# A change to a kernel

A Trainium2 kernel in raw Bass. Each change is traced through the code before it is run; then its result is given, and at the end why.

## The inputs

From the reference program:

~~~python
D_MODEL = 1024
BATCH = 1
SEQ = 256
DEPTH = 2
MIX_WIDTH = D_MODEL
HEAD_DIM = 64
ATTN_WIDTH = D_MODEL // 2
N_Q_HEADS = ATTN_WIDTH // HEAD_DIM
N_KV_HEADS = N_Q_HEADS // 4
KV_WIDTH = N_KV_HEADS * HEAD_DIM
WINDOW = 128
BLOCK = 128
ROPE_THETA = 500000.0
ROPE_DIM = HEAD_DIM // 4
CONV_WIDTH = D_MODEL // 4
CONV_K = 3
POOL_WIDTH = D_MODEL // 4
POOL_WINDOWS = (2, 4, 8, 16)
POOL_GROUP = POOL_WIDTH // len(POOL_WINDOWS)
IN_WIDTH = ATTN_WIDTH + 2 * KV_WIDTH + 3 * CONV_WIDTH + POOL_WIDTH
IN_SPLITS = (ATTN_WIDTH,
             ATTN_WIDTH + KV_WIDTH,
             ATTN_WIDTH + 2 * KV_WIDTH,
             ATTN_WIDTH + 2 * KV_WIDTH + CONV_WIDTH,
             ATTN_WIDTH + 2 * KV_WIDTH + 2 * CONV_WIDTH,
             ATTN_WIDTH + 2 * KV_WIDTH + 3 * CONV_WIDTH)
PEER_HEADS = 8
PEER_NKEYS = 128
PEER_EXPERTS = PEER_NKEYS * PEER_NKEYS
PEER_QDIM = 256
PEER_TOPK = 16
PEER_CHUNK = 128
EPS = 1e-6
MASK_VALUE = -1e30
DEPTH_2 = 1
MIX_WIDTH_2 = D_MODEL
def setup_inputs(seed=0):
    out = dict(first_inputs(seed))
    for name, value in second_inputs(seed + 1).items():
        if name != "x":
            out[name + "_2"] = value
    return out
def setup_inputs(seed=0):
    import zlib
    import numpy as np
    out = dict(_drawn_inputs(seed))
    spreads = {}
    factors = {'norm1_g': 3.465,
     'norm2_g': 3.67,
     'q_norm_g': 8.0,
     'k_norm_g': 8.0,
     'attn_sink': 8.0,
     'mix_norm_w_2': 2.824,
     's5_lambda_re_2': 64.0,
     's5_lambda_im_2': 37.752,
     's5_log_dt_2': 38.032,
     's5_b_re_2': 52.384,
     's5_b_im_2': 52.056,
     's5_c_re_2': 54.224,
     's5_c_im_2': 52.008,
     'ssd_conv_b_2': 6.32,
     'ssd_d_2': 168.807,
     'ssd_norm_w_2': 4.289,
     'xa_norm_w_2': 8.0,
     'mem_norm_w_2': 8.0,
     'ffn_norm_w_2': 4.759,
     'ffn_conv_b_2': 33.946,
     'final_norm_w_2': 21.977}
    for name, (base, spread) in spreads.items():
        noise = np.random.default_rng([zlib.crc32(name.encode()), seed]).standard_normal(out[name].shape)
        drawn = base * np.exp(spread * noise) if base else spread * noise
        out[name] = __import__('jax').numpy.asarray(drawn.astype(out[name].dtype))
    for name, factor in factors.items():
        out[name] = (out[name] * factor).astype(out[name].dtype)
    return out
~~~

## The kernel

This version passes the check below. Parts that the changes do not touch are left out, as marked.

~~~python
import math
from contextlib import ExitStack
import concourse.bass as bass
from concourse import mybir
ALU = mybir.AluOpType
ACT = mybir.ActivationFunctionType
F32 = mybir.dt.float32
F32R = mybir.dt.float32r
I32 = mybir.dt.int32
U32 = mybir.dt.uint32
AX_X = mybir.AxisListType.X
P = 128
T = 256
TT = T // P
D = 1024
KD = D // P
DEPTH = 2
EPS = 1e-6
NEG = -1e30
SLOTS = 8
HIGHS = 4
U_PARAMS, N_PARAMS = 0, 2
U_ADA, N_ADA = 2, 16
U_IN, N_IN = 18, 14
U_ADB, N_ADB = 32, 32
U_OUT, N_OUT = 64, 8
U_WQ, N_WQ = 72, 16
U_EXP, N_EXP = 88, 256
PER_LAYER = U_EXP + N_EXP
# ... lines 30 to 39 left out
L_N1, L_N2, L_BADA, L_QG, L_KG, L_CONV, L_PSC, L_SINK = 0, 8, 16, 64, 65, 66, 72, 74
L_COLS = 90
# ... lines 42 to 47 left out
W_CW, W_CB, W_SN, W_SD, W_UD = _cols(56), _cols(14), _cols(6), _cols(6), _cols(2)
W_FW, W_FB = _cols(66), _cols(22)
W_LR, W_LI, W_DT = _cols(8), _cols(8), _cols(8)
W_DTB, W_ALOG = _cols(12), _cols(12)
W_COLS = _at
_at = 0
C_ID, C_ONE, C_BLK, C_ROT, C_TRI, C_CAUS = (_cols(128) for _ in range(6))
# ... lines 55 to 60 stand in the diff
    if i < 2 * AHEAD:
        return i if i < 2 else 2 * i - 2 - i % 2
    if i < 4 * AHEAD - 2:
        return 4 * ((i - 2 * AHEAD) // 2) + 4 + i % 2
    return i
def layer_stream(layer):
    first = layer * PER_LAYER
    parts = [("params", U_PARAMS, N_PARAMS), ("ada", U_ADA, N_ADA), ("in", U_IN, N_IN),
             ("adb", U_ADB, N_ADB - HOISTED), ("out", U_OUT, N_OUT), ("wq", U_WQ, N_WQ)]
# ... lines 70 to 77 stand in the diff
def hoisted_units(layer):
    own = [(layer * PER_LAYER + U_ADB + i, 16 + i) for i in range(N_ADB - HOISTED, N_ADB)]
    after = (layer + 1) * PER_LAYER
    rest = [(after + U_ADA + i, i) for i in range(N_ADA)] + [(after + U_ADB + i, 16 + i) for i in range(N_ADB - HOISTED)]
    return own + rest if layer + 1 < DEPTH else own
PLACES = [layer_stream(layer) for layer in range(DEPTH)]
STREAM = [u for units, _ in PLACES for u in units] + list(range(BASE2, UNITS))
STARTS = [sum(len(units) for units, _ in PLACES[:n]) for n in range(DEPTH + 1)]
# ... lines 86 to 88 left out
    def mark(self, ins, name):
        self.n[name] = self.n.get(name, 0) + 1
        ins.then_inc(self.sems(name), 1)
# ... lines 92 to 94 left out
    def wait(self, name, value):
        self.eng.wait_ge(self.sems(name), value)
def program(nc, wstream, consts, mixconst, crow, xT, memT, pos, vec2, s5b, s5c, wglu, wdt, out):
    ctx = ExitStack()
    with ctx:
        def sb(name, shape, dt=F32):
            return ctx.enter_context(nc.sbuf_tensor(name, shape, dt))
        def two(name, shape):
            at = -(-nc.sbuf_base // 32) * 32
# ... lines 104 to 107 left out
        def rounded(at, *shape):
            return nc.alloc_sbuf_tensor_at(f"part_at_{at}", [P, *shape], F32R, offset=arena_at + 4 * at)[:, :, :]
        RING, RING_LO = two("ring", [P, SLOTS, D])
        H, H_LO = two("normed", [P, KD, T])
        WK, WK_LO = two("work", [P, 2, D])
        HOT = nc.alloc_sbuf_tensor_at("one_hots", [P, HIGHS, D], F32, offset=-(-nc.sbuf_base // 32) * 32)
        RING_HI = sb("ring_hi", [P, HIGHS, D], F32R)
        H32 = WK[:, :, :].rearrange("p a (k t) -> p (a k) t", t=T)
        STAGE = HOT[:, HIGHS - 1, :].rearrange("p (s c) -> p s c", s=2)
        H_HI = sb("normed_hi", [P, KD, T], F32R)
        X = sb("residual", [P, KD, T])
        CST = sb("consts_sb", [P, C_COLS])
        LV = sb("layer_vectors", [P, L_COLS])
        PK = sb("pool_and_keys", [P, 512])
        MOD = sb("modulation", [P, 48])
# ... lines 123 to 128 stand in the diff
        CROW_KEPT = nc.dram_tensor("c_row_kept", (P, D), F32, kind="Internal").ap()
        RAW = [PK[:, 0:512], RS[:, 0:2, :].rearrange("p a t -> p (a t)"), J[:, 0:2, :].rearrange("p a t -> p (a t)")]
        loaded = [ctx.enter_context(nc.semaphore(f"loaded{i}")) for i in range(SLOTS)]
        units_used = ctx.enter_context(nc.semaphore("units_used"))
        pool_of = [ctx.enter_context(nc.semaphore(f"stage{i}")) for i in range(120)]
        named = {}
        def S(name):
            if name not in named:
                named[name] = pool_of[len(named)]
            return named[name]
# ... lines 139 to 144 left out
        def col(t, c):
            return t[:, c:c + 1]
        ident = CST[:, C_ID:C_ID + P]
        ones = CST[:, C_ONE:C_ONE + P]
        blk64 = CST[:, C_BLK:C_BLK + P]
        rot = CST[:, C_ROT:C_ROT + P]
# ... lines 151 to 155 left out
        class Arena:
# ... lines 157 to 172 left out
            def split(self, *shape):
# ... lines 174 to 177 left out
        def stream(sp, base, u0, u1):
            for n in range(base + u0, base + u1):
                sp.wait_ge(units_used, n - (SLOTS - 1))
                sp.dma_start(RING[:, n % SLOTS, :], wstream[STREAM[n]]).then_inc(loaded[n % SLOTS], 16)
        def arrived(eng, base, u):
            eng.wait_ge(loaded[u % SLOTS], base * (16 // SLOTS) + 16 * (u // SLOTS + 1))
        def used(base, u):
            return base + (u + 1)
        class Tiles:
            def __init__(self):
                self.n = 0
            def bank(self, pe):
                return self.bank_after(pe, "bank_emptied")
            def bank_after(self, pe, emptied):
                if self.n >= 4:
                    pe.wait_ge(S(emptied), self.n - 3)
                self.n += 1
                return 2 + (self.n - 1) % 4
            def linear(self, pe, base, u0, n, hi, lo, s0):
                for i in range(n):
                    b = self.bank(pe)
                    pe.wait_ge(S("split"), s0 + i + 1)
                    unit_product(pe, PS[:, b, 0:T], u0 + i, hi, lo).then_inc(units_used, 1)
        def parts_of(u):
            return RING_HI[:, u % HIGHS, :], RING_LO[:, u % SLOTS, :]
        def unit_product(pe, dst, u, hi, lo):
            w_hi, w_lo = parts_of(u)
            for k in range(KD):
                o = slice(k * P, (k + 1) * P)
                pe.matmul(dst, w_hi[:, o], hi[:, k, :], start=(k == 0), stop=False)
                pe.matmul(dst, w_hi[:, o], lo[:, k, :], start=False, stop=False)
                mm = pe.matmul(dst, w_lo[:, o], hi[:, k, :], start=False, stop=(k == KD - 1))
            return mm
# ... lines 211 to 219 left out
        def split_high(act, base, u, fresh):
            arrived(act.eng, base, u)
            if not fresh:
                act.eng.wait_ge(units_used, base + (u - HIGHS + 1))
# ... lines 224 to 228 left out
        def operand_high(act, hi, full, n, ready, name):
            for k in range(n):
                act.wait(ready, k + 1)
# ... lines 232 to 236 left out
        class Drain:
            def __init__(self, eng):
                self.eng, self.n = eng, 0
            def __call__(self):
                self.n += 1
                return 2 + (self.n - 1) % 4
        def norm_squares(act, src, sq, name):
            act(nc.scalar.activation(sq, src, ACT.Square), name + "_squares")
        def norm_sum(pe, sq, n, name, bank=1):
# ... lines 246 to 249 left out
        def norm_inverse(v, width, name, bank=1):
# ... lines 251 to 284 left out
        with nc.Block() as block:
            @block.sync
            def _(sp):
                sp.dma_start(CST[:, :], consts).then_inc(S("inputs"), 16)
                sp.dma_start(X[:, :, :], xT).then_inc(S("inputs"), 16)
                sp.dma_start(posi, pos).then_inc(S("inputs"), 16)
                for u in range(SLOTS):
                    sp.dma_start(RING[:, u, :], wstream[STREAM[u]]).then_inc(loaded[u], 16)
# ... lines 293 to 298 stand in the diff
                reduce_angle(v, red, ang, tmp)
                quarter_turn(v, red2, red, tmp)
            @block.scalar
            def _(sc):
                act = Steps(sc, S)
                act.wait("angle", 10)
                act(sc.activation(COSSIN[:, 0, :], red2, ACT.Sin), "tables")
                act(sc.activation(COSSIN[:, 1, :], red, ACT.Sin), "tables")
        end_of_block()
        at = {}
        for layer in range(DEPTH):
            base = STARTS[layer]
            place = PLACES[layer][1]
            S_ADA, S_IN, S_ADB, S_OUT, S_WQ, S_EXP = (place[n] for n in ("ada", "in", "adb", "out", "wq", "exp"))
            S_END = S_EXP + N_EXP
            a = Arena()
            CROW = a(D)
            MASK = a(512)
# ... lines 317 to 323 stand in the diff
            VP = a(2, 2, P)
            CU = a(2, T + 2)
            CY = a(2, T)
# ... lines 327 to 343 stand in the diff
                def _(pool):
                    pool.memset(VP, 0.0).then_inc(S("cleared"), 1)
                    pool.memset(CU, 0.0).then_inc(S("cleared"), 1)
                    pool.memset(PU, 0.0).then_inc(S("cleared"), 1)
                @block.tensor
                def _(pe):
# ... lines 350 to 408 stand in the diff
                    arrived(sc, base, 0)
                    sc.activation(LV[:, :], RING[:, 0, 0:L_COLS], ACT.Copy).then_inc(units_used, 1)
                    arrived(sc, base, 1)
                    sc.activation(PK[:, :], RING[:, 1, 0:512], ACT.Copy).then_inc(units_used, 1)
                    norm_squares(act, X[:, :, :], SQ, "n1")
                    norm_root(act, "n1")
                    if layer == 0:
                        act.wait("c_row", 16)
                        act(sc.activation(CROW, CROW, ACT.Silu), "c_act")
# ... lines 418 to 447 stand in the diff
                def _(dve):
                    v = Steps(dve, S)
                    dve.wait_ge(units_used, base + N_PARAMS)
# ... lines 451 to 469 stand in the diff
                    for i in range(HIGHS):
# ... lines 471 to 517 stand in the diff
                        v(dve.tensor_scalar(CY[:, i, :], CU[:, i, 0:T], w[0], None, ALU.mult), "conv")
# ... lines 519 to 525 stand in the diff
                        hi = T + 16 - lo
                        v(dve.tensor_tensor(dst[:, :, lo:hi], src[:, :, lo - m:hi - m], src[:, :, lo + n:hi + n],
                                            ALU.add), "pool")
                    for g, src in enumerate((P2, P4, P8, P16)):
# ... lines 530 to 575 stand in the diff
            Q = a(16, T)
            KS = a(32, P)
            V16 = a(32, 16)
            I16 = a(32, 16, dt=U32)
# ... lines 580 to 594 left out
            with nc.Block() as block:
                @block.sync
                def _(sp):
                    stream(sp, base, S_WQ + SLOTS, S_EXP)
                    def spill(p):
                        sp.wait_ge(S("ahead_gelu"), p + 1)
                        sp.dma_start(SPILL[layer, p], STAGE[:, p % 2, :]).then_inc(S(f"spilled{p % 2}"), 16)
# ... lines 602 to 606 left out
                    for q in range(2):
                        sp.wait_ge(S(f"spilled{q}"), 16 * (AHEAD // 2))
                @block.tensor
                def _(pe):
# ... lines 611 to 613 left out
                    def keys(h):
# ... lines 615 to 617 left out
                        for m in range(4):
                            tt, half = m // 2, m % 2
# ... lines 620 to 622 left out
                    for h in range(8):
                        for i in (2 * h, 2 * h + 1):
                            b = tiles.bank_after(pe, "q_copied")
                            pe.wait_ge(S("split"), i + 1)
                            unit_product(pe, PS[:, b, 0:T], S_WQ + i, H_HI, H_LO).then_inc(units_used, 1)
# ... lines 628 to 631 left out
                    def ahead():
                        for p in range(AHEAD):
                            if p >= 2:
                                pe.wait_ge(S("ahead_gelu"), p - 1)
                            for e in range(2):
                                u = S_EXP + 2 * p + e
                                arrived(pe, base, u)
                                for k in range(KD):
# ... lines 640 to 642 left out
                                    if k == KD - 1:
                                        mm.then_inc(units_used, 1)
                                    yield
                    first = ahead()
# ... lines 647 to 667 left out
                def _(sc):
# ... lines 669 to 674 left out
                    nxt = Drain(sc)
# ... lines 676 to 679 left out
                    for i in range(N_WQ):
                        sc.wait_ge(units_used, used(base, S_WQ + i))
# ... lines 682 to 688 left out
                    def ahead_gelu(p):
                        sc.wait_ge(units_used, used(base, S_EXP + 2 * p + 1))
# ... lines 691 to 792 left out
            with nc.Block() as block:
# ... lines 794 to 799 left out
                def _(sp):
                    def reload(p):
                        if p >= 3:
                            sp.wait_ge(S("weighted"), p - 2)
# ... lines 804 to 894 left out
                def _(dve):
                    def low(i, r):
                        dve.wait_ge(S("high"), r * SLOTS + (i + 1 - V0))
                        dve.tensor_tensor(RING_LO[:, i % SLOTS, :], RING[:, i % SLOTS, :],
                                          RING_HI[:, i % HIGHS, :].bitcast(F32), ALU.subtract).then_inc(S("split"), 1)
# ... lines 900 to 966 left out
        base = STARTS[DEPTH]
# ... lines 968 to 977 left out
        there, a.at = a.at, here
        SYQ = a(6, T)
        mix_at = a.at
        MIX = a(8, T)
        a.at = max(a.at, there)
# ... lines 983 to 988 left out
        there, a.at = a.at, here
        SQ = a(KD, T)
        a.at = there
# ... lines 992 to 1005 left out
        MIX_LO = rounded(mix_at, 8, T)
        with nc.Block() as block:
# ... lines 1008 to 1079 left out
                pe.wait_ge(S("bank_emptied"), tiles.n)
# ... lines 1081 to 1105 left out
            def _(sc):
# ... lines 1107 to 1121 left out
                nxt = Drain(sc)
# ... lines 1123 to 1144 left out
                for i in range(14):
                    act.wait("convolved", i + 1)
                    act.mark(sc.activation(XC[:, i, :], XC[:, i, :], ACT.Silu,
                                           bias=V2[:, W_CB + i:W_CB + i + 1]), "xbc")
# ... lines 1149 to 1165 left out
            def _(dve):
# ... lines 1167 to 1242 left out
                nxt = Drain(dve)
# ... lines 1244 to 1275 left out
                v(dve.tensor_copy(LAST, PS[:, b, 24:48].rearrange("p (a b) -> p a b", a=2)), "bank_emptied")
# ... lines 1277 to 1301 left out
                    v(dve.tensor_copy(CB[:, g, :], PS[:, nxt(), 0:384]), "bank_emptied")
# ... lines 1303 to 1341 left out
                v.mark(dve.tensor_copy(MIX_HI2[:, 2:8, :], MIX[:, 2:8, :]), "mix_low")
# ... lines 1343 to 1357 left out
                    v.mark(dve.tensor_tensor(X[:, i, :], PS[:, nxt(), 0:T], X[:, i, :], ALU.add), "bank_emptied")
# ... lines 1359 to 1361 left out
        a.at = keep
        MEM = a(8, T)
        MN, MN_LO, MN_HI = a.split(8, T)
        SQ, SQ2 = a(8, T), a(8, T)
# ... lines 1366 to 1369 left out
        MX, NMX, SUM = a(8), a(8), a(8)
        PTX = a(4, 2, T)
        with nc.Block() as block:
# ... lines 1373 to 1425 left out
            def _(sc):
# ... lines 1427 to 1436 left out
                nxt = Drain(sc)
# ... lines 1438 to 1448 left out
                for h in range(4):
                    act.wait("maxed", h + 1)
                    for qt in range(TT):
                        i = 2 * h + qt
                        act.mark(sc.activation(EX[:, i, :], PS[:, h % 2, qt * T:(qt + 1) * T], ACT.Exp,
                                               bias=NMX[:, i:i + 1], scale=1.0 / 16, accum_out=SUM[:, i:i + 1]), "exps")
# ... lines 1455 to 1460 left out
            def _(dve):
# ... lines 1462 to 1483 left out
                nxt = Drain(dve)
# ... lines 1485 to 1488 left out
                    v(dve.tensor_copy(PTX[:, h, :, :].rearrange("p a b -> p (a b)"), PS[:, nxt(), :]), "bank_emptied")
                for c in range(8):
                    v.wait("attended", c + 1)
                    v(dve.tensor_copy(OX[:, c, :], PS[:, nxt(), 0:T]), "bank_emptied")
# ... lines 1493 to 1497 left out
                    v.mark(dve.tensor_tensor(X[:, i, :], PS[:, nxt(), 0:T], X[:, i, :], ALU.add), "bank_emptied")
# ... lines 1499 to 1501 left out
        a.at = keep
        SQ = a(KD, T)
# ... lines 1504 to 1506 left out
        with nc.Block() as block:
# ... lines 1508 to 1543 left out
            def _(sc):
# ... lines 1545 to 1551 left out
                for f in range(N_FF):
# ... lines 1553 to 1557 left out
                    act(sc.activation(CV[:, f % 2, :], CV[:, f % 2, :], ACT.Silu,
                                      bias=V2[:, W_FB + f:W_FB + f + 1]), "silu")
# ... lines 1560 to 1622 left out
    for qt in range(TT):
# ... lines 1624 to 1634 left out
def kernel(**inputs):
# ... lines 1636 to 1647 left out
    for l in range(DEPTH):
# ... lines 1649 to 1653 left out
        pv[:, L_QG] = np.tile(g["q_norm_g"][l], 2)
# ... lines 1655 to 1664 left out
        ada = g["w_ada"][l].T.reshape(N_ADA + N_ADB, P, D)
# ... lines 1666 to 1699 left out
    for at, name in ((W_MIX, "mix_norm_w_2"), (W_XA, "xa_norm_w_2"), (W_MEM, "mem_norm_w_2"),
                     (W_FFN, "ffn_norm_w_2"), (W_SN, "ssd_norm_w_2"), (W_CB, "ssd_conv_b_2"),
                     (W_UD, "s5_d_2"), (W_FB, "ffn_conv_b_2")):
# ... lines 1703 to 1739 left out
~~~

## The check

Each version is built for the chip and then run in the instruction-level simulator with its race detector on. The run must end, and the outputs must be finite and agree with the reference within bounds. A version can fail by a data race, a semaphore race, a deadlock, NaN or inf, wrong values, a read of memory that it has not written, or a refusal by the build. The simulator fills memory that was never written with NaN and refuses most reads of bytes that still belong to an earlier tile.

## Change 1, to the kernel above

~~~diff
--- before.py
+++ after.py
@@ -55,6 +55,7 @@
 C_IOTA, C_I16, C_INV = _cols(128), _cols(16), _cols(1)
 C_COLS = _at
 C_MASK, C_CNT = 0, 512
+IN_ORDER = (4, 0, 1, 2, 3) + tuple(range(5, N_IN))
 HOISTED = 8
 HOIST_AT = 14
 def expert_unit(i):
@@ -70,8 +71,9 @@
     units, place = [], {}
     for name, u, n in parts:
         place[name] = len(units)
-        if layer == 0 or name not in ("ada", "adb"):
-            units += range(first + u, first + u + n)
+        order = IN_ORDER if name == "in" else range(n)
+        if name != "adb" and (layer == 0 or name != "ada"):
+            units += [first + u + i for i in order]
     place["exp"] = len(units)
     units += [first + U_EXP + expert_unit(i) for i in range(N_EXP)]
     return units, place
@@ -123,6 +125,7 @@
         S1G = sb("scale_gain", [P, 16])
         RS = sb("rstd", [P, 3, T])
         COSSIN = sb("rope", [P, 2, T])
+        EPS_COL = sb("eps", [P, 1])[:, :]
         J = sb("routes", [P, 3, T])
         PS = ctx.enter_context(nc.psum_tensor("banks", [P, 8, 512], F32))
         SPILL = nc.dram_tensor("spill", (DEPTH, AHEAD, P, 512), F32, kind="Internal").ap()
@@ -293,6 +296,7 @@
             @block.vector
             def _(dve):
                 v = Steps(dve, S)
+                v.mark(dve.memset(EPS_COL, EPS), "eps")
                 v.wait("inputs", 48)
                 v(dve.tensor_copy(posf, posi), "pos")
                 v(dve.tensor_scalar(ang, posf, invf, None, ALU.mult), "pos")
@@ -317,7 +321,8 @@
             INV_CNT = a(2, T)
             Z = a(14, T)
             SQ = a(KD, T)
-            QSQ, QVAR, QN, QR, QT = (a(5, T) for _ in range(5))
+            QSQ, QSTD, QN, QR = (a(5, T) for _ in range(4))
+            QT = a(2, T)
             SC = a(16, T)
             MX, NMX, ESK, SUM = a(16), a(16), a(16), a(16)
             PT = a(8, 2, T)
@@ -327,17 +332,36 @@
             PU, P2, P4, P8, P16 = (a(2, T + 16) for _ in range(5))
             PL = a(2, T)
             MIX, MIX_LO, MIX_HI = a.split(8, T)
+            late = a(D)
+            ADB = [SQ[:, 0:4, :].rearrange("p a b -> p (a b)"), SQ[:, 4:8, :].rearrange("p a b -> p (a b)"), late]
+            N_LATE = N_ADB - HOISTED if layer == 0 else 0
             with nc.Block() as block:
                 @block.sync
                 def _(sp):
                     if layer == 0:
                         sp.dma_start(CROW, crow).then_inc(S("c_row"), 16)
                     sp.dma_start(AR[:, D:2 * D], mixconst).then_inc(S("mix_consts"), 16)
+                    def late_unit(k):
+                        if k < N_LATE:
+                            if k >= 3:
+                                sp.wait_ge(S("modulated"), k - 2)
+                            sp.dma_start(ADB[k % 3], wstream[layer * PER_LAYER + U_ADB + k])\
+                                .then_inc(S(f"late{k % 3}"), 16)
                     if layer == 0:
                         stream(sp, base, SLOTS, S_IN)
                         sp.wait_ge(S("c_act"), 1)
                         sp.dma_start(CROW_KEPT, CROW).then_inc(S("c_row_kept"), 16)
-                    stream(sp, base, max(SLOTS, S_IN if layer == 0 else 0), S_WQ + SLOTS)
+                    stream(sp, base, max(SLOTS, S_IN if layer == 0 else 0), S_OUT + 4)
+                    sp.wait_ge(S("n1_sum"), 1)
+                    for k in range(3):
+                        late_unit(k)
+                    stream(sp, base, S_OUT + 4, S_OUT + 8)
+                    for k in range(3, 8):
+                        late_unit(k)
+                    for i in range(N_OUT):
+                        stream(sp, base, S_WQ + i, S_WQ + i + 1)
+                        late_unit(8 + 2 * i)
+                        late_unit(9 + 2 * i)
                     if layer == 0:
                         sp.wait_ge(S("c_row_kept"), 16)
                 @block.gpsimd
@@ -350,59 +374,105 @@
                     pe.wait_ge(units_used, base + N_PARAMS)
                     norm_sum(pe, SQ, KD, "n1")
                     pe.wait_ge(S("h_low"), KD)
-                    tiles = Tiles()
-                    tiles.linear(pe, base, S_IN, N_IN, H_HI, H_LO, 0)
-                    pe.wait_ge(S("qk_squares"), 1)
-                    for i in range(5):
-                        b = tiles.bank(pe)
-                        pe.matmul(PS[:, b, 0:T], blk64, QSQ[:, i, :], start=True, stop=True)\
+                    def unit(i):
+                        if i >= 4:
+                            pe.wait_ge(S("z_copied"), i - 3)
+                        pe.wait_ge(S("split"), i + 1)
+                        unit_product(pe, PS[:, 2 + i % 4, 0:T], S_IN + i, H_HI, H_LO).then_inc(units_used, 1)
+                    def qk_sum(i):
+                        pe.wait_ge(S("qk_squares"), i + 1)
+                        if i >= 2:
+                            pe.wait_ge(S("qk_std"), i - 1)
+                        pe.matmul(PS[:, 6 - 6 * (i % 2), 0:T], blk64, QSQ[:, i, :], start=True, stop=True)\
                             .then_inc(S("qk_sums"), 1)
-                    pe.wait_ge(S("qk_normed"), 2)
-                    for i in range(5):
-                        b = tiles.bank(pe)
-                        pe.matmul(PS[:, b, 0:T], rot, QN[:, i, :], start=True, stop=True)\
+                    def rotate(i):
+                        pe.wait_ge(S("qk_normed"), i + 1)
+                        if i == 1:
+                            pe.wait_ge(S("qk_std"), 5)
+                        if i >= 2:
+                            pe.wait_ge(S("rot_taken"), i - 1)
+                        pe.matmul(PS[:, 7 - i % 2, 0:T], rot, QN[:, i, :], start=True, stop=True)\
                             .then_inc(S("qk_rotated"), 1)
-                    b = tiles.bank(pe)
-                    for kt in range(TT):
-                        mm = pe.transpose(PS[:, b, kt * P:(kt + 1) * P], Z[:, 5, kt * P:(kt + 1) * P], ident)
-                    mm.then_inc(S("v_turned"), 1)
-                    pe.wait_ge(S("qk_roped"), 1)
-                    for hh in range(8):
+                    def turn_values():
+                        pe.wait_ge(S("z_copied"), 6)
+                        for kt in range(TT):
+                            mm = pe.transpose(PS[:, 1, kt * P:(kt + 1) * P], Z[:, 5, kt * P:(kt + 1) * P], ident)
+                        mm.then_inc(S("v_turned"), 1)
+                    def score(hh):
                         j, half = hh // 2, hh % 2
                         rows = slice(64 * half, 64 * half + 64)
-                        b = tiles.bank(pe)
+                        pe.wait_ge(S("qk_roped"), j + 2)
+                        if hh == 0:
+                            pe.wait_ge(S("qk_std"), 5)
+                        if hh == 1:
+                            pe.wait_ge(S("v_padded"), 2)
+                        if hh >= 2:
+                            pe.wait_ge(S("score_taken"), hh - 1)
                         for qt in range(TT):
-                            mm = pe.matmul(PS[:, b, qt * T:(qt + 1) * T], QR[rows, j, qt * P:(qt + 1) * P],
-                                           QR[rows, 4, :], start=True, stop=True)
+                            mm = pe.matmul(PS[:, hh % 2, qt * T:(qt + 1) * T], QR[rows, j + 1, qt * P:(qt + 1) * P],
+                                           QR[rows, 0, :], start=True, stop=True)
                         mm.then_inc(S("scored"), 1)
-                    pe.wait_ge(S("pooled"), 1)
-                    for i in range(2):
-                        b = tiles.bank(pe)
-                        pe.matmul(PS[:, b, 0:T], PK[:, i * P:(i + 1) * P], PL[:, i, :], start=True, stop=True)\
-                            .then_inc(S("pool_mixed"), 1)
-                    at["pool"] = tiles.n
-                    pe.wait_ge(S("probs"), 1)
-                    for hh in range(8):
-                        b = tiles.bank(pe)
+                    unit(0)
+                    for i in range(5):
+                        unit(i + 1)
+                        qk_sum(i)
+                    unit(6)
+                    turn_values()
+                    rotate(0)
+                    for i in range(1, 5):
+                        unit(6 + i)
+                        rotate(i)
+                    for i in range(3):
+                        unit(11 + i)
+                        score(2 * i)
+                        score(2 * i + 1)
+                    score(6)
+                    score(7)
+                    def turn_probs(hh):
+                        pe.wait_ge(S("probs"), hh // 4 + 1)
+                        if hh < 4:
+                            pe.wait_ge(S("z_copied"), N_IN)
+                        else:
+                            pe.wait_ge(S("probs_taken"), hh - 3)
                         for kt in range(TT):
                             for qt in range(TT):
-                                mm = pe.transpose(PS[:, b, kt * T + qt * P:kt * T + (qt + 1) * P],
+                                mm = pe.transpose(PS[:, 2 + hh % 4, kt * T + qt * P:kt * T + (qt + 1) * P],
                                                   SC[:, 2 * hh + qt, kt * P:(kt + 1) * P], ident)
                         mm.then_inc(S("probs_turned"), 1)
-                    at["attended"] = tiles.n
-                    pe.wait_ge(S("v_padded"), 1)
-                    pe.wait_ge(S("bank_emptied"), tiles.n)
-                    for j in range(4):
-                        b = tiles.bank(pe)
+                    def attend(j):
+                        pe.wait_ge(S("probs_taken"), 2 * j + 2)
+                        if j < 2:
+                            pe.wait_ge(S("score_taken"), 8)
+                        else:
+                            pe.wait_ge(S("mix_low"), j - 1)
                         for n in range(4):
                             half, kt = n // 2, n % 2
-                            mm = pe.matmul(PS[:, b, 0:T], VP[:, kt, half, :], PT[:, 2 * j + half, kt, :],
+                            mm = pe.matmul(PS[:, j % 2, 0:T], VP[:, kt, half, :], PT[:, 2 * j + half, kt, :],
                                            start=(n == 0), stop=(n == 3))
                         mm.then_inc(S("attended"), 1)
-                    pe.wait_ge(S("conv_mixed"), 2)
-                    pe.wait_ge(S("bank_emptied"), tiles.n)
-                    pe.wait_ge(S("mix_low"), 5)
-                    tiles.linear(pe, base, S_OUT, N_OUT, MIX_HI, MIX_LO, N_IN)
+                    for hh in range(4):
+                        turn_probs(hh)
+                    pe.wait_ge(S("pooled"), 1)
+                    pe.wait_ge(S("qk_std"), 5)
+                    pe.wait_ge(S("rot_taken"), 5)
+                    for i in range(2):
+                        pe.matmul(PS[:, 6 + i, 0:T], PK[:, i * P:(i + 1) * P], PL[:, i, :], start=True, stop=True)\
+                            .then_inc(S("pool_mixed"), 1)
+                    attend(0)
+                    attend(1)
+                    for hh in range(4, 8):
+                        turn_probs(hh)
+                    attend(2)
+                    attend(3)
+                    pe.wait_ge(S("side_low"), 3)
+                    pe.wait_ge(S("mix_low"), 4)
+                    for i in range(N_OUT):
+                        if i < 4:
+                            pe.wait_ge(S("probs_taken"), 5 + i)
+                        else:
+                            pe.wait_ge(S("x_mixed"), i - 3)
+                        pe.wait_ge(S("split"), N_IN + i + 1)
+                        unit_product(pe, PS[:, 2 + i % 4, 0:T], S_OUT + i, MIX_HI, MIX_LO).then_inc(units_used, 1)
                 @block.scalar
                 def _(sc):
                     act = Steps(sc, S)
@@ -418,30 +488,56 @@
                     for i in range(HIGHS):
                         split_high(act, base, S_IN + i, True)
                     operand_high(act, H_HI, H, KD, "n1_applied", "h_high")
-                    nxt = Drain(sc)
+                    def standard(i):
+                        act.wait("qk_sums", i + 1)
+                        act.mark(sc.activation(QSTD[:, i, :], PS[:, 6 - 6 * (i % 2), 0:T], ACT.Sqrt,
+                                               bias=EPS_COL, scale=1.0 / 64), "qk_std")
                     for i in range(N_IN):
                         sc.wait_ge(units_used, used(base, S_IN + i))
-                        b = nxt()
-                        act.mark(sc.activation(Z[:, i, :], PS[:, b, 0:T], ACT.Copy), "bank_emptied")
+                        if i < 5:
+                            act.mark(sc.activation(QSQ[:, i, :], PS[:, 2 + i % 4, 0:T], ACT.Square), "qk_squares")
+                        act.mark(sc.activation(Z[:, i, :], PS[:, 2 + i % 4, 0:T], ACT.Copy), "z_copied")
                         if i + HIGHS < N_IN:
                             split_high(act, base, S_IN + i + HIGHS, False)
-                    act.wait("bank_emptied", N_IN)
-                    act(sc.activation(QSQ, Z[:, 0:5, :], ACT.Square), "qk_squares")
-                    act.wait("qk_inverse", 1)
-                    act(sc.activation(QVAR, QVAR, ACT.Sqrt), "qk_rstd")
-                    act.wait("maxes", 2)
-                    act(sc.activation(ESK, ESK, ACT.Exp), "sink_exp")
-                    for i in range(16):
-                        act.mark(sc.activation(SC[:, i, :], SC[:, i, :], ACT.Exp, bias=NMX[:, i:i + 1],
-                                               accum_out=SUM[:, i:i + 1]), "exps")
+                        if 2 <= i < 7:
+                            standard(i - 2)
+                        if i == 7:
+                            act.wait("v_turned", 1)
+                            act.wait("cleared", 3)
+                            vt = PS[:, 1, 0:T].rearrange("p (k h d) -> p k h d", k=2, h=2)
+                            act.mark(sc.activation(VP[:, :, 0, 0:64], vt[:, :, 0, :], ACT.Copy), "v_padded")
+                            act.mark(sc.activation(VP[:, :, 1, 64:128], vt[:, :, 1, :], ACT.Copy), "v_padded")
+                    def exponentials(g):
+                        act.wait("maxes", 2 * g + 2)
+                        act.mark(sc.activation(ESK[:, 8 * g:8 * g + 8], ESK[:, 8 * g:8 * g + 8], ACT.Exp), "sink_exp")
+                        for i in range(8 * g, 8 * g + 8):
+                            act.mark(sc.activation(SC[:, i, :], SC[:, i, :], ACT.Exp, bias=NMX[:, i:i + 1],
+                                                   accum_out=SUM[:, i:i + 1]), "exps")
+                    exponentials(0)
+                    exponentials(1)
                     for i in range(HIGHS):
                         split_high(act, base, S_OUT + i, False)
+                    def probs_copy(hh):
+                        act.wait("probs_turned", hh + 1)
+                        act.mark(sc.activation(PT[:, hh, :, :].rearrange("p a b -> p (a b)"), PS[:, 2 + hh % 4, :],
+                                               ACT.Copy), "probs_taken")
+                    def attended_high(j):
+                        act.wait("attended", j + 1)
+                        act.mark(sc.activation(MIX_HI[:, j, :], PS[:, j % 2, 0:T], ACT.Copy), "mix_high")
+                    for hh in range(4):
+                        probs_copy(hh)
                     act.wait("conv_mixed", 2)
-                    act.wait("bank_emptied", at["pool"])
-                    act.mark(sc.activation(MIX_HI[:, 4:8, :], MIX[:, 4:8, :], ACT.Copy), "mix_high")
-                    for j in range(4):
-                        act.wait("bank_emptied", at["attended"] + j + 1)
-                        act.mark(sc.activation(MIX_HI[:, j, :], MIX[:, j, :], ACT.Copy), "mix_high")
+                    act.mark(sc.activation(MIX_HI[:, 4:6, :], MIX[:, 4:6, :], ACT.Copy), "side_high")
+                    for i in range(2):
+                        act.wait("pool_mixed", i + 1)
+                        act.mark(sc.activation(MIX_HI[:, 6 + i, :], PS[:, 6 + i, 0:T], ACT.Copy,
+                                               scale=LV[:, L_PSC + i:L_PSC + i + 1]), "side_high")
+                    attended_high(0)
+                    attended_high(1)
+                    for hh in range(4, 8):
+                        probs_copy(hh)
+                    attended_high(2)
+                    attended_high(3)
                     for i in range(HIGHS, N_OUT):
                         split_high(act, base, S_OUT + i, False)
                 @block.vector
@@ -451,19 +547,18 @@
                     norm_inverse(v, D, "n1")
                     if layer == 0:
                         v.wait("c_act", 1)
-                    def modulation(u0, n, c):
-                        for i in range(n if layer == 0 else 0):
-                            u = u0 + i
+                        for i in range(N_ADA):
+                            u = S_ADA + i
                             arrived(dve, base, u)
                             dve.tensor_tensor_reduce(RING[:, u % SLOTS, :], RING[:, u % SLOTS, :], CROW, 1.0, 0.0,
-                                                     ALU.mult, ALU.add, MOD[:, c + i:c + i + 1])\
-                                .then_inc(units_used, 1)
-                    modulation(S_ADA, N_ADA, 0)
-                    ready = 16
-                    if layer == 0:
+                                                     ALU.mult, ALU.add, MOD[:, i:i + 1]).then_inc(units_used, 1)
                         dve.wait_ge(units_used, used(base, S_ADA + N_ADA - 1))
-                    else:
-                        ready = 40
+                    def modulation(k0, k1):
+                        for k in range(k0, min(k1, N_LATE)):
+                            dve.wait_ge(S(f"late{k % 3}"), 16 * (k // 3 + 1))
+                            v.mark(dve.tensor_tensor_reduce(ADB[k % 3], ADB[k % 3], CROW, 1.0, 0.0, ALU.mult, ALU.add,
+                                                            MOD[:, 16 + k:17 + k]), "modulated")
+                    ready = 16 if layer == 0 else 40
                     v(dve.tensor_tensor(MOD[:, 0:ready], MOD[:, 0:ready], LV[:, L_BADA:L_BADA + ready], ALU.add), "mod")
                     v(dve.tensor_scalar(S1G[:, 0:8], MOD[:, 8:16], 1.0, None, ALU.add), "mod")
                     v(dve.tensor_tensor(S1G[:, 0:8], S1G[:, 0:8], LV[:, L_N1:L_N1 + 8], ALU.mult), "mod")
@@ -471,47 +566,67 @@
                         split_low(v, S_IN + i, i)
                     norm_apply(v, H[:, :, :], X[:, :, :], S1G[:, 0:8], MOD[:, 0:8], "n1")
                     operand_low(v, H_LO, H, H_HI, KD, "h_high", "h_low")
-                    for i in range(HIGHS, N_IN):
+                    def low(i):
                         split_low(v, S_IN + i, i)
-                    dve.wait_ge(units_used, used(base, S_IN + N_IN - 1))
-                    modulation(S_ADB, 3, 16)
-                    nxt = Drain(dve)
-                    nxt.n = N_IN
-                    v.n["bank_emptied"] = N_IN
-                    for i in range(5):
-                        v.wait("qk_sums", i + 1)
-                        v(dve.tensor_scalar(QVAR[:, i, :], PS[:, nxt(), 0:T], 1.0 / 64, EPS, ALU.mult, ALU.add),
-                          "bank_emptied")
-                    v(dve.reciprocal(QVAR, QVAR), "qk_inverse")
-                    modulation(S_ADB + 3, 2, 19)
-                    v.wait("qk_rstd", 1)
-                    v(dve.scalar_tensor_tensor(QN[:, 0:4, :], Z[:, 0:4, :], LV[:, L_QG:L_QG + 1], QVAR[:, 0:4, :],
-                                               ALU.mult, ALU.mult), "qk_normed")
-                    v(dve.scalar_tensor_tensor(QN[:, 4, :], Z[:, 4, :], LV[:, L_KG:L_KG + 1], QVAR[:, 4, :],
-                                               ALU.mult, ALU.mult), "qk_normed")
-                    v(dve.tensor_tensor(QR, QN, COSSIN[:, 0:1, :].to_broadcast([P, 5, T]), ALU.mult), "qk_cos")
-                    modulation(S_ADB + 5, 1, 21)
-                    for i in range(5):
+                    def qk_norm(i):
+                        gain = L_KG if i == 0 else L_QG
+                        v.wait("qk_std", i + 1)
+                        v(dve.reciprocal(QSTD[:, i, :], QSTD[:, i, :]), "qk_inverse")
+                        v(dve.scalar_tensor_tensor(QN[:, i, :], Z[:, i, :], LV[:, gain:gain + 1], QSTD[:, i, :],
+                                                   ALU.mult, ALU.mult), "qk_normed")
+                        v.mark(dve.tensor_tensor(QR[:, i, :], QN[:, i, :], COSSIN[:, 0, :], ALU.mult), "qk_cos")
+                    def qk_rope(i):
                         v.wait("qk_rotated", i + 1)
-                        v(dve.tensor_tensor(QT[:, i, :], PS[:, nxt(), 0:T], COSSIN[:, 1, :], ALU.mult),
-                          "bank_emptied")
-                    v(dve.tensor_tensor(QR, QR, QT, ALU.add), "qk_roped")
-                    v.wait("v_turned", 1)
-                    v.wait("cleared", 3)
-                    b = nxt()
-                    vt = PS[:, b, 0:T].rearrange("p (k h d) -> p k h d", k=2, h=2)
-                    v(dve.tensor_copy(VP[:, :, 0, 0:64], vt[:, :, 0, :]), "v_padded")
-                    v(dve.tensor_copy(VP[:, :, 1, 64:128], vt[:, :, 1, :]), "bank_emptied")
-                    v.wait("mix_consts", 16)
-                    modulation(S_ADB + 6, 2, 22)
-                    for hh in range(8):
+                        v(dve.tensor_tensor(QT[:, i % 2, :], PS[:, 7 - i % 2, 0:T], COSSIN[:, 1, :],
+                                            ALU.mult), "rot_taken")
+                        v.wait("qk_cos", i + 1)
+                        v.mark(dve.tensor_tensor(QR[:, i, :], QR[:, i, :], QT[:, i % 2, :], ALU.add), "qk_roped")
+                    def take_score(hh):
                         v.wait("scored", hh + 1)
                         v(dve.scalar_tensor_tensor(SC[:, 2 * hh:2 * hh + 2, :].rearrange("p a b -> p (a b)"),
-                                                   PS[:, nxt(), :], 0.125, MASK, ALU.mult, ALU.add), "bank_emptied")
-                    v(dve.tensor_reduce(MX, SC, AX_X, ALU.max), "max")
-                    v(dve.tensor_tensor(MX, MX, LV[:, L_SINK:L_SINK + 16], ALU.max), "max")
-                    v(dve.tensor_scalar(NMX, MX, -1.0, None, ALU.mult), "maxes")
-                    v(dve.tensor_tensor(ESK, LV[:, L_SINK:L_SINK + 16], MX, ALU.subtract), "maxes")
+                                                   PS[:, hh % 2, :], 0.125, MASK, ALU.mult, ALU.add), "score_taken")
+                        v.mark(dve.tensor_reduce(MX[:, 2 * hh:2 * hh + 2], SC[:, 2 * hh:2 * hh + 2, :], AX_X, ALU.max),
+                               "max")
+                    def maxes(g):
+                        o, s = slice(8 * g, 8 * g + 8), slice(L_SINK + 8 * g, L_SINK + 8 * g + 8)
+                        v.wait("max", 5 * g + 4)
+                        v(dve.tensor_tensor(MX[:, o], MX[:, o], LV[:, s], ALU.max), "max")
+                        v.mark(dve.tensor_scalar(NMX[:, o], MX[:, o], -1.0, None, ALU.mult), "maxes")
+                        v.mark(dve.tensor_tensor(ESK[:, o], LV[:, s], MX[:, o], ALU.subtract), "maxes")
+                    def probabilities(g):
+                        o = slice(8 * g, 8 * g + 8)
+                        v.wait("exps", 8 * g + 8)
+                        v.wait("sink_exp", g + 1)
+                        v(dve.tensor_tensor(SUM[:, o], SUM[:, o], ESK[:, o], ALU.add), "soft")
+                        v(dve.reciprocal(SUM[:, o], SUM[:, o]), "soft")
+                        v.mark(dve.tensor_tensor(SC[:, o, :], SC[:, o, :], SUM[:, o].unsqueeze(2).to_broadcast([P, 8, T]),
+                                                 ALU.mult), "probs")
+                    low(4)
+                    low(5)
+                    low(6)
+                    qk_norm(0)
+                    low(7)
+                    qk_norm(1)
+                    low(8)
+                    qk_norm(2)
+                    low(9)
+                    low(10)
+                    qk_norm(3)
+                    low(11)
+                    qk_rope(0)
+                    low(12)
+                    qk_norm(4)
+                    qk_rope(1)
+                    low(13)
+                    qk_rope(2)
+                    qk_rope(3)
+                    qk_rope(4)
+                    v.wait("mix_consts", 16)
+                    for hh in range(4):
+                        take_score(hh)
+                    maxes(0)
+                    v.wait("cleared", 3)
+                    v.wait("z_copied", 12)
                     v(dve.tensor_tensor(CU[:, :, 1:T + 1], Z[:, 10:12, :], Z[:, 6:8, :], ALU.mult), "conv")
                     for i in range(2):
                         w = [LV[:, L_CONV + 2 * n + i:L_CONV + 2 * n + i + 1] for n in range(3)]
@@ -519,7 +634,12 @@
                         for n in (1, 2):
                             v(dve.scalar_tensor_tensor(CY[:, i, :], CU[:, i, n:n + T], w[n], CY[:, i, :],
                                                        ALU.mult, ALU.add), "conv")
-                        v(dve.tensor_tensor(MIX[:, 4 + i, :], CY[:, i, :], Z[:, 8 + i, :], ALU.mult), "conv_mixed")
+                        v.mark(dve.tensor_tensor(MIX[:, 4 + i, :], CY[:, i, :], Z[:, 8 + i, :], ALU.mult), "conv_mixed")
+                    for hh in range(4, 8):
+                        take_score(hh)
+                    maxes(1)
+                    probabilities(0)
+                    v.wait("z_copied", 14)
                     v(dve.tensor_copy(PU[:, :, 8:8 + T], Z[:, 12:14, :]), "pool")
                     for dst, src, lo, m, n in ((P2, PU, 1, 1, 0), (P4, P2, 2, 1, 1), (P8, P4, 4, 2, 2),
                                                (P16, P8, 8, 4, 4)):
@@ -530,46 +650,39 @@
                         r = slice(64 * (g % 2), 64 * (g % 2) + 64)
                         v(dve.tensor_tensor(PL[r, g // 2, :], src[r, g // 2, 8:8 + T], INV_CNT[r, g // 2, :],
                                             ALU.mult), "pool")
-                    v(dve.tensor_tensor(PL, PL, Z[:, 12:14, :], ALU.subtract), "pooled")
-                    for i in range(2):
-                        v.wait("pool_mixed", i + 1)
-                        v(dve.tensor_scalar(MIX[:, 6 + i, :], PS[:, nxt(), 0:T], LV[:, L_PSC + i:L_PSC + i + 1],
-                                            None, ALU.mult), "bank_emptied")
-                    modulation(S_ADB + 8, 16, 24)
-                    v.wait("exps", 16)
-                    v.wait("sink_exp", 1)
-                    v(dve.tensor_tensor(SUM, SUM, ESK, ALU.add), "soft")
-                    v(dve.reciprocal(SUM, SUM), "soft")
-                    v(dve.tensor_tensor(SC, SC, SUM.unsqueeze(2).to_broadcast([P, 16, T]), ALU.mult), "probs")
-                    for hh in range(8):
-                        v.wait("probs_turned", hh + 1)
-                        v(dve.tensor_copy(PT[:, hh, :, :].rearrange("p a b -> p (a b)"), PS[:, nxt(), :]),
-                          "bank_emptied")
-                    if layer == 0:
-                        dve.wait_ge(units_used, used(base, S_ADB + N_ADB - HOISTED - 1))
-                        v(dve.tensor_tensor(MOD[:, 16:40], MOD[:, 16:40], LV[:, L_BADA + 16:L_BADA + 40], ALU.add),
-                          "mod")
-                    v(dve.tensor_scalar(S1G[:, 8:16], MOD[:, 32:40], 1.0, None, ALU.add), "mod")
-                    v(dve.tensor_tensor(S1G[:, 8:16], S1G[:, 8:16], LV[:, L_N2:L_N2 + 8], ALU.mult), "mod")
+                    v.mark(dve.tensor_tensor(PL, PL, Z[:, 12:14, :], ALU.subtract), "pooled")
+                    probabilities(1)
                     for i in range(HIGHS):
                         split_low(v, S_OUT + i, N_IN + i)
+                    modulation(0, 8)
+                    v.wait("side_high", 1)
+                    v.mark(dve.tensor_tensor(MIX_LO[:, 4:6, :], MIX[:, 4:6, :], MIX_HI[:, 4:6, :].bitcast(F32),
+                                             ALU.subtract), "side_low")
+                    for i in range(2):
+                        v.wait("side_high", i + 2)
+                        v.mark(dve.scalar_tensor_tensor(MIX_LO[:, 6 + i, :], PS[:, 6 + i, 0:T],
+                                                        LV[:, L_PSC + i:L_PSC + i + 1], MIX_HI[:, 6 + i, :].bitcast(F32),
+                                                        ALU.mult, ALU.subtract), "side_low")
                     for j in range(4):
-                        v.wait("attended", j + 1)
-                        v(dve.tensor_copy(MIX[:, j, :], PS[:, nxt(), 0:T]), "bank_emptied")
-                    v.wait("mix_high", 1)
-                    v.mark(dve.tensor_tensor(MIX_LO[:, 4:8, :], MIX[:, 4:8, :], MIX_HI[:, 4:8, :].bitcast(F32),
-                                             ALU.subtract), "mix_low")
-                    for j in range(4):
-                        v.wait("mix_high", j + 2)
-                        v.mark(dve.tensor_tensor(MIX_LO[:, j, :], MIX[:, j, :], MIX_HI[:, j, :].bitcast(F32),
+                        v.wait("mix_high", j + 1)
+                        v.mark(dve.tensor_tensor(MIX_LO[:, j, :], PS[:, j % 2, 0:T], MIX_HI[:, j, :].bitcast(F32),
                                                  ALU.subtract), "mix_low")
+                    if layer == 0:
+                        v.wait("modulated", 8)
+                        v(dve.tensor_tensor(MOD[:, 16:24], MOD[:, 16:24], LV[:, L_BADA + 16:L_BADA + 24], ALU.add), "mod")
                     for i in range(N_OUT):
                         if i + HIGHS < N_OUT:
                             split_low(v, S_OUT + i + HIGHS, N_IN + i + HIGHS)
                         dve.wait_ge(units_used, used(base, S_OUT + i))
-                        v.mark(dve.scalar_tensor_tensor(X[:, i, :], PS[:, nxt(), 0:T], col(MOD[:, 16:24], i),
-                                                        X[:, i, :], ALU.mult, ALU.add), "bank_emptied")
-                    v.wait("bank_emptied", nxt.n)
+                        v.mark(dve.scalar_tensor_tensor(X[:, i, :], PS[:, 2 + i % 4, 0:T], col(MOD[:, 16:24], i),
+                                                        X[:, i, :], ALU.mult, ALU.add), "x_mixed")
+                        modulation(8 + 2 * i, 10 + 2 * i)
+                    if layer == 0:
+                        v.wait("modulated", N_LATE)
+                        v(dve.tensor_tensor(MOD[:, 24:40], MOD[:, 24:40], LV[:, L_BADA + 24:L_BADA + 40], ALU.add), "mod")
+                    v(dve.tensor_scalar(S1G[:, 8:16], MOD[:, 32:40], 1.0, None, ALU.add), "mod")
+                    v(dve.tensor_tensor(S1G[:, 8:16], S1G[:, 8:16], LV[:, L_N2:L_N2 + 8], ALU.mult), "mod")
+                    v.wait("x_mixed", N_OUT)
             end_of_block()
             a = Arena()
             SQ = a(KD, T)
~~~

### Trace

1. Hunks in order.
- `IN_ORDER`: input units reordered, K first.
- `layer_stream`: "adb" leaves the ring stream.
- `EPS_COL`: a [P,1] tile, memset in the first block.
- Arena: `QVAR` becomes `QSTD`, `QT` shrinks to two tiles, `late` and three `ADB` buffers appear, two of them over `SQ`.
- Sync: `late_unit`, semaphores `late0..2` and `modulated`.
- PE: fixed banks 0..7, interleaved phases.
- ACT: `z_copied`, `qk_std`, `v_padded`, `probs_taken`, `side_high`, `mix_high`.
- DVE: per-tile norm/rope/score, `modulation`, `side_low`, `mix_low`, `x_mixed`.

2. Does the shorter stream break `arrived`, whose target `base * (16 // SLOTS) + ...` needs base divisible by 8? Layer 0 was 2+16+14+24+8+16+256 = 336 and is now 312 = 8*39. Layer 1 stays 296 = 8*37. The places are S_IN=18, S_OUT=32, S_WQ=40, S_EXP=56 in layer 0, and 2, 16, 24, 40 in layer 1. S_OUT was 56, so residues modulo 8 and 4 are kept. Closed.

3. Does the order agree? Position 0 carries unit 4 (K), positions 1..4 carry Q, and 5..13 are unchanged. `gain = L_KG if i == 0`, the score operands `QR[rows, j + 1, ...]` and `QR[rows, 0, :]`, and V in `Z[:, 5]` match this.

4. Late units. `N_LATE` is 24 and the calls give k = 0..2, 3..7, then 8+2i and 9+2i up to 23. DMA k waits `modulated` k-2, meaning that k-3, the same buffer's last user, is done. DVE waits `16 * (k // 3 + 1)`, and no semaphore has two DMAs in flight. Columns 16+k are 16..39, and `hoisted_units` starts at column 16+24 = 40. Is SQ still being read? `sp.wait_ge(S("n1_sum"), 1)` holds the first write. That name's increment is in the left-out body of `norm_sum`; its call passes "n1".

5. Can sync and DVE lock? `stream` to S_OUT+4 ends at n=35, waiting for 28 used units. n=39 waits for 32, all of IN, which needs nothing from `modulation`. S_WQ+0 (n=40) waits for 33, OUT unit 0. DVE at that moment has done modulation(0,8), so late 8 (needs 6) and late 9 (needs 7) go. At i=7, late 22 and 23 need 20 and 21 and 22 are done. No cycle. The stream ends at S_WQ+8, where the next block begins.

6. PE against ACT in the IN phase.
- Trip 0: unit 0, unit 1, `qk_sum(0)` waits `qk_squares` 1, given by ACT after unit 0.
- Trip 2: unit 3, `qk_sum(2)` waits `qk_std` 1. `standard(0)` runs at ACT i=2, which needs unit 2 and qk_sums 1, both issued earlier.
- Trip 4: unit 5, `qk_sum(4)` waits std 3, given at ACT i=4, which needs unit 4.
- `turn_values` waits z_copied 6.
ACT i=7 needs unit 7. PE reaches it after `rotate(0)`, which needs qk_normed 1.

7. DVE order. low(7) needs the high of ACT i=3, low(10) that of i=6, low(11) that of i=7. Unit 7 needs split 8, that is low(7), already done. low(12) needs ACT i=8 and unit 8, behind `rotate(1)`, which waits qk_normed 2 and qk_std 5. qk_norm(1) precedes low(8), and std 5 comes at ACT i=6. low(13) needs ACT i=9 and unit 9, behind `rotate(2)` with qk_normed 3 and rot_taken 1, both before it. `rotate(4)` needs qk_normed 5 and rot_taken 3. No cycle.

8. Banks.
- Sums use 6,0,6,0,6; rotations use 7,6,7,6,7, and `rotate(1)` waits qk_std 5, freeing bank 6.
- Score 0 enters bank 0 after qk_std 5; score 1 enters bank 1 after v_padded 2; later ones wait `score_taken` hh-1.
- Pool products take 6 and 7 after rot_taken 5.
- attend(0) and attend(1) take 0 and 1 after score_taken 8; attend(2) waits mix_low 1, itself behind mix_high 1.
- turn_probs(0..3) wait z_copied 14; 4..7 wait probs_taken 1..4.
- OUT 0..3 wait probs_taken 5..8, OUT 4..7 wait x_mixed 1..4.
Can ACT and DVE read one bank together? DVE reads bank 6+i only after `side_high` i+2, and bank j%2 only after `mix_high` j+1. ACT has moved to another bank by then, and attend(2) cannot refill bank 0 before mix_low 1. Closed.

9. Softmax counts. Four marks of "max" then `v.wait("max", 5 * g + 4)` = 4; the tensor_tensor makes 5; four more make 9 = 5+4. `maxes` gives 2 per group, matching 2g+2; exps 8 and 16; sink_exp 1 and 2. Rows 0..7 are heads 0..3, as `hh // 4 + 1` assumes.
ACT enters exponentials(1) before the OUT highs and waits maxes 4. DVE gives these before `probabilities(0)`, which needs exps 8 only. Closed.

10. Same-engine hazards through `mark`. The QR add waits qk_cos i+1; the MX use waits "max"; MOD waits modulated 8 and 24. QT[0] is rewritten at rope(2) after rope(0)'s marked add read it; the DVE queue is strict FIFO per the Trainium skill's PSUM page, and rope(1)'s self-waited `rot_taken` instruction, issued after that add, stands between, so DVE's wait on it covers the add. Does Z[:, i] reach qk_norm? DVE waits qk_std i+1, whose instruction is two trips behind Z[:, i] on ACT. The low(i+4) and later waits also follow later ACT work, and ACT is strict FIFO; the detector's treatment of that transitivity is not shown.

11. `EPS_COL` is written by a mark that nothing waits on. It is the first DVE instruction of the first block, many self-waited DVE steps follow it, and the block ends before ACT reads it. `end_of_block` is left out.

12. Values. Sqrt(sum/64 + EPS) then reciprocal equals the old form. For MIX tiles 6 and 7, hi = round(PS*scale) and lo = PS*scale - hi, sound without writing MIX. Tiles 0..3 likewise. VP halves are written by ACT after `cleared` 3, and PE waits v_padded 2 before score(1), ahead of attend. Each DVE instruction has one PSUM input. ACT takes a [P,1] bias and scale, which the ScalarE page allows.

13. Ring highs. S_OUT+i waits units_used base + S_OUT+i-3, so unit S_OUT-4+i is consumed. For i ≥ 4, OUT unit i-4 must be done, and DVE's `split_low(S_OUT + 4)` sits before x_mixed 1, while OUT 0 needs only split 15, done earlier. Closed.

14. Space. The arena gains 1024 - 768 = 256 words, 1 KiB, plus a tiny eps tile. The arena size is left out, so the total cannot be formed. Semaphore names grow by about a dozen in a pool of 120, whose resetting is unseen.

15. No fault was found in the printed lines. The riskiest new access is the late DMA into `SQ`, closed by `sp.wait_ge(S("n1_sum"), 1)` and `sp.wait_ge(S("modulated"), k - 2)`. Remaining risk is the detector's view of unwaited marks, and the space limit. The forecast is a pass.

Verdict before the run: it passes the check (chance of passing: 77 in 100).

### Result

The version passed the check. It also gave the right result on a Trainium2 chip.

## Why change 1 passed

A near version deadlocked:

~~~text
DeadlockException: Deadlock detected!
simulate(): machine quiescent with 18 timeline(s) still parked — deadlock:
  core 0 I-1169: parked on SemWait { wait: SyncWait { sync_type: semaphore, id: 108, ant_name: Some("units_used"), wait_mode: sem_ge_imm, wait_value: Some(33), wait_reg: None }, receive_overhead_ns: 8 }
  core 0 I-1475: parked on SemWait { wait: SyncWait { sync_type: semaphore, id: 144, ant_name: Some("stage35"), wait_mode: sem_ge_imm, wait_value: Some(19), wait_reg: None }, receive_overhead_ns: 7 }
[cut]
~~~

From that version to this one:

~~~diff
--- before.py
+++ after.py
@@ -465,5 +465,6 @@
                     attend(2)
                     attend(3)
-                    pe.wait_ge(S("mix_low"), 8)
+                    pe.wait_ge(S("side_low"), 3)
+                    pe.wait_ge(S("mix_low"), 4)
                     for i in range(N_OUT):
                         if i < 4:
~~~

The PE stream gates the OUT products on two counters, and neither target may exceed what DVE can deliver before it needs an OUT product. DVE marks `side_low` three times: once for `MIX_LO[:, 4:6, :]` and once each for tiles 6 and 7. It marks `mix_low` four times, in `for j in range(4)`. `pe.wait_ge(S("side_low"), 3)` and `pe.wait_ge(S("mix_low"), 4)` meet those totals. All seven marks stand before DVE's OUT loop and need no OUT product.

The near version waited for `S("mix_low"), 8`, a count that four marks cannot reach. OUT unit 0 was never issued, so `units_used` stayed at 32 in layer 0. The message shows a timeline parked on `units_used` 33, which is `used(base, S_OUT)`, the wait of `split_high` for S_OUT+4 and the ring wait for n=40. The wait on `stage35` for 19 is likely DVE's `split_low(v, S_OUT + i + HIGHS, ...)` waiting for high part 19. PE's own wait is not in the printed part.

The rule comes from the code: a `wait_ge` needs at least its target in increments that do not depend on that wait.

The trace in hindsight. The forecast was right. Steps 5 to 8 and 13 carry it by tracing the progress of the queues, but no step counted the OUT gate: three `side_low` marks and four `mix_low` marks, the place where the near version failed.

Step 9, "needs exps 8 only": `probabilities(0)` also waits `sink_exp` 1, which ACT gives before those exps. Step 13, "OUT 0 needs only split 15": it also needs `side_low` 3, `mix_low` 4 and `probs_taken` 5. Neither changes the conclusion.

Steps 4, 11 and 14 rested partly on left-out bodies or sizes. The pass settles, for the checker, step 10's doubt about transitive order, step 11's unwaited mark and step 14's space. The chip run gave the right result.

To carry over. When a change splits one semaphore's increments over two names or changes how many tiles are marked, count every printed increment of each name ahead of each wait, and check that none depends on the work behind that wait.
